# A change to a kernel

A Trainium2 kernel in Tile. Each change is traced through the code before it is run; then its result is given, and at the end why.

## The inputs

From the reference program:

~~~python
D_MODEL = 1024
BATCH = 1
SEQ = 512
DEPTH = 2
GRID_W = 64
N_MEM = 256
HEAD_DIM = 64
NA_HEADS = 6
NA_KH = 8
NA_KW = 16
DIL_PAIRS = ((128, 1), (512, 4), (2048, 16))
DIL_HEADS_PER_GROUP = 2
DIL_HEADS = 6
MEM_HEADS = 4
D_A = 384
D_B = 384
D_B_OUT = 128
D_M = 256
N_BRANCH = 3
D_IN = 3 * D_A + 3 * D_B + D_M + N_BRANCH * D_MODEL
D_FF = 2816
CONV_W = 3
Q_BLOCK = 128
RMS_EPS = 1e-6
NEG_INF = -1e30
kernel_name = 'hybrid_na_dilated_mem_encoder'
_drawn_inputs = setup_inputs
def setup_inputs(seed: int = 0) -> dict:
    key = jax.random.key(seed)
    ks = jax.random.split(key, 20)
    f32 = jnp.float32
    def nrm(k, shape, scale):
        return jax.random.normal(k, shape, f32) * scale
    def gain(k, shape):
        return 1.0 + 0.05 * jax.random.normal(k, shape, f32)
    return {
        'x': nrm(ks[0], (BATCH, SEQ, D_MODEL), 1.0),
        'mem': nrm(ks[1], (BATCH, N_MEM, D_MODEL), 1.0),
        'mem_norm_g': gain(ks[2], (D_MODEL,)),
        'g_pre_mix': gain(ks[3], (DEPTH, D_MODEL)),
        'w_in': nrm(ks[4], (DEPTH, D_MODEL, D_IN), D_MODEL ** -0.5),
        'rpb_na': nrm(ks[5], (DEPTH, NA_HEADS, 2 * NA_KH - 1, 2 * NA_KW - 1), 0.5),
        'w_mem_kv': nrm(ks[6], (DEPTH, D_MODEL, 2 * D_M), D_MODEL ** -0.5),
        'b_gate': nrm(ks[7], (DEPTH, N_BRANCH, D_MODEL), 0.1),
        'w_br_a': nrm(ks[8], (DEPTH, D_A, D_MODEL), D_A ** -0.5),
        'w_br_b': nrm(ks[9], (DEPTH, D_B_OUT, D_MODEL), D_B_OUT ** -0.5),
        'w_br_m': nrm(ks[10], (DEPTH, D_M, D_MODEL), D_M ** -0.5),
        'w_out': nrm(ks[11], (DEPTH, D_MODEL, D_MODEL), D_MODEL ** -0.5),
        'g_post_mix': gain(ks[12], (DEPTH, D_MODEL)),
        'g_pre_ffn': gain(ks[13], (DEPTH, D_MODEL)),
        'w_up': nrm(ks[14], (DEPTH, D_MODEL, 2 * D_FF), D_MODEL ** -0.5),
        'conv_w': nrm(ks[15], (DEPTH, CONV_W, 2 * D_FF), CONV_W ** -0.5),
        'conv_b': nrm(ks[16], (DEPTH, 2 * D_FF), 0.02),
        'w_down': nrm(ks[17], (DEPTH, D_FF, D_MODEL), D_FF ** -0.5),
        'g_post_ffn': gain(ks[18], (DEPTH, D_MODEL)),
    }
def setup_inputs(seed=0):
    import zlib
    import numpy as np
    out = dict(_drawn_inputs(seed))
    spreads = {}
    factors = {}
    for name, (base, spread) in spreads.items():
        noise = np.random.default_rng([zlib.crc32(name.encode()), seed]).standard_normal(out[name].shape)
        drawn = base * np.exp(spread * noise) if base else spread * noise
        out[name] = __import__('jax').numpy.asarray(drawn.astype(out[name].dtype))
    for name, factor in factors.items():
        out[name] = (out[name] * factor).astype(out[name].dtype)
    return out
~~~

## The kernel

This version passes the check below. Parts that the changes do not touch are left out, as marked.

~~~python
import heapq
import concourse.bass as bass
import concourse.tile as tile
from concourse import mybir
from concourse._compat import with_exitstack
F32 = mybir.dt.float32
F32R = mybir.dt.float32r
AF = mybir.ActivationFunctionType
ALU = mybir.AluOpType
AX = mybir.AxisListType
D_MODEL = 1024
SEQ = 512
GRID_W = 64
N_MEM = 256
NA_HEADS = 6
MEM_HEADS = 4
D_FF = 2816
KD = D_MODEL // 128
NIN = 44
NFF = D_FF // 128
RMS_EPS = 1e-6
# ... lines 22 to 39 stand in the diff
        self.clk, self.seq = 0.0, 0
        self.jobs, self.waiting, self.flags = [], [], set()
        self.prev, self.busy = None, False
    def pe(self, inst, cost):
        ins = inst.ins
        if self.prev is not None:
            self.tc.add_manual_dep(ins, self.prev.name, ORDER, reason="issue order")
        self.prev = ins
        self.clk += cost
    def spawn(self, gen, delay=0.0):
        self.seq += 1
        heapq.heappush(self.jobs, (self.clk + delay, self.seq, gen))
    def _step(self):
        due, _, gen = heapq.heappop(self.jobs)
        self.clk = max(self.clk, due)
# ... lines 55 to 59 left out
        if isinstance(got, str):
            if got in self.flags:
                self.spawn(gen)
            else:
                self.waiting.append((got, gen))
# ... lines 65 to 69 left out
    def give(self, flag):
        self.flags.add(flag)
        for f, gen in [w for w in self.waiting if w[0] == flag]:
            self.spawn(gen)
        self.waiting = [w for w in self.waiting if w[0] != flag]
    def need(self, *flags):
        for f in flags:
            while f not in self.flags:
                self._step()
class Counted:
    def __init__(self, engine, wv, fixed, rate):
        self.engine, self.wv, self.fixed, self.rate, self.t = engine, wv, fixed, rate, 0.0
    def __getattr__(self, name):
        op = getattr(self.engine, name)
        def issue(*args, **kw):
            out = kw["out"] if "out" in kw else args[0]
            n = 1
            for d in out.shape[1:]:
                n *= d
            self.t = max(self.t, self.wv.clk) + self.fixed + n * self.rate
            return op(*args, **kw)
        return issue
@with_exitstack
def tile_hybrid_encoder(ctx, tc, xT, memT, memg, vecs, rpb, w_in, w_kv, w_bra, w_brb, w_brm,
                        w_out, w_up, w_down, c_ident, c_mask, c_tab0, c_tab1, out):
    nc = tc.nc
# ... lines 96 to 103 stand in the diff
    ps_s = ctx.enter_context(tc.tile_pool(name="ps_s", bufs=2, space=bass.MemoryType.PSUM))
    ps_t = ctx.enter_context(tc.tile_pool(name="ps_t", bufs=2, space=bass.MemoryType.PSUM))
    ps_o = ctx.enter_context(tc.tile_pool(name="ps_o", bufs=1, space=bass.MemoryType.PSUM))
    uid, last_copy, last_act, crit, last_lo = [0], [None], [None], [None], {}
    wv = Woven(tc)
    def nm(s):
        uid[0] += 1
# ... lines 111 to 118 stand in the diff
        return tp.tile(list(shape), F32, tag="y", name=nm("y"), bufs=8)
    def small(tag, bufs, shape=(128, 256)):
        return tp.tile(list(shape), F32, tag=tag, name=nm(tag), bufs=bufs)
    def smalls(n=2):
        return sp.tile([128, n], F32, tag="st", name=nm("st"))
    def mmbank(shape=(128, 512)):
        return ps_mm.tile(list(shape), F32, tag="mm", name=nm("mm"))
    def sbank(shape=(128, 512)):
        return ps_s.tile(list(shape), F32, tag="s", name=nm("s"))
    def tbank(shape=(128, 512)):
        return ps_t.tile(list(shape), F32, tag="pt", name=nm("pt"))
    def obank(p=64):
        return ps_o.tile([p, 512], F32, tag="o", name=nm("o"))
    def f32(ap):
        return ap.bitcast(F32)
# ... lines 134 to 161 stand in the diff
    tab0 = const.tile([128, 2, 515], F32, name="tab0")
    tab1 = const.tile([128, 2, 256], F32, name="tab1")
    def behind(ins, other):
        if other is not None and ins is not other:
            tc.add_manual_dep(ins, other.name, ORDER, reason="issue order")
# ... lines 167 to 175 stand in the diff
            split(raw, hi, lo, eng)
            behind(last_copy[0], after)
            return [(hi[:, k, :], lo[:, k, :]) for k in range(K)]
        n = 512 // C
        w = []
        for k in range(0, K, n):
            c = min(n, K - k)
            hi, lo = slot(F32R, (128, c, C)), slot(F32R, (128, c, C))
            split(raw[:, k:k + c, :], hi, lo, eng)
            w += [(hi[:, i, :], lo[:, i, :]) for i in range(c)]
        return w
    def mm(ps, a, b, first, last, cost):
# ... lines 188 to 194 stand in the diff
    def transposes(ps, srcs):
        for i, s in enumerate(srcs):
            wv.pe(nc.tensor.transpose(ps[:, 128 * i:128 * i + 128], s, ident), 0.11)
    def linear(ps, w, rhs, cols=FULL, c0=0, k0=0, total=None):
        n = len(w)
        total = total or n
        for k in range(n):
            mm3(ps, [t[:, c0:c0 + 128] for t in w[k]], [t[:, cols] for t in rhs[k0 + k]],
                k0 + k == 0, k0 + k == total - 1, cols.stop - cols.start)
            wv.tick()
    def mm_stacked(ps, q, kh, kl, n):
        cost = n / 2400.0
        mm(ps, q, kh, True, False, cost)
        mm(ps, q, kl, False, True, cost)
    def part(hi, lo, src, scale):
        if scale is None:
            split(src, hi, lo)
# ... lines 212 to 214 left out
    def stack_split(ps, tiles, scale=None, pv=lambda t: t, tv=lambda t: t):
        for t, row in zip(tiles, (0, 64)):
            part(tv(t[row:row + 64]), tv(t[64 - row:128 - row]), pv(ps[row:row + 64]), scale)
    def twice_split(ps, his, los, scale=None, eng=None):
        for hi, lo, row in zip(his, los, (0, 64)):
            own, other = slice(row, row + 64), slice(64 - row, 128 - row)
            part(hi[own], lo[own], ps[own], scale)
            eng.tensor_copy(hi[other], hi[own])
            eng.tensor_copy(lo[other], lo[own])
# ... lines 224 to 226 left out
        ps = tbank()
# ... lines 228 to 231 left out
    def transpose_split(srcs, slot=big):
        ps = tbank()
# ... lines 234 to 237 left out
    def sumsq_add(acc, src, first, slot=None, eng=None):
        if first:
            ACT.activation(acc, src, AF.Square)
        else:
            n = acc.shape[-1]
            sq = slot((128, 256)) if slot else small("sq2", 4) if n == 256 else small("sq", 1, (128, 512))
            ACT.activation(sq, src, AF.Square)
            (eng or V).tensor_add(acc, acc, sq)
    def acctile():
        return small("acc", 2, (128, 512))
    def rstd_job(accs, n, box):
        nb = n // 128
        bank = tbank((128, n + nb))
        pr, pt = bank[:, 0:n], bank[:, n:n + nb]
        for i, a in enumerate(accs):
            for b in range(nb):
                mm(pt[:, b:b + 1], a[:, 128 * b:128 * b + 128], mean, i == 0 and b == 0,
                   i == len(accs) - 1 and b == nb - 1, 0.11)
# ... lines 256 to 308 stand in the diff
        for k in range(KD):
            t = slot(F32R, (128, 2, N_MEM))
            normed(raws[k], mg[:, k:k + 1], box[0], t[:, 0, :], t[:, 1, :])
            hm.append((t[:, 0, :], t[:, 1, :]))
        yield 1.2
        wv.give(f"mem{l}")
    def mem_v_job(l, vT, vm):
        yield 1.2
        pt = sbank((128, 2, 128))
        transposes(pt.rearrange("p a b -> p (a b)"), [vT[:, 128 * j:128 * j + 128] for j in range(2)])
        t = big(F32R, (128, 2, 2, 2, 64))
# ... lines 320 to 329 stand in the diff
                t, u = big(F32R, (128, 2, N_MEM)), big(F32R, (128, 2, N_MEM))
                twice_split(ps, (t[:, 0, :], t[:, 1, :]), (u[:, 0, :], u[:, 1, :]), None, MDUP)
                km.append((t, u))
            else:
                vT = big(F32, (128, 256))
                ACT.copy(vT, ps)
                wv.spawn(mem_v_job(l, vT, vm))
# ... lines 337 to 343 stand in the diff
        n = len(hs)
        ws, pss = grp
        for i in range(0, len(ws), 2):
            for k in range(n):
                rhs = [t[:, half] for t in hs[k]]
                for w, ps in zip(ws[i:i + 2], pss[i:i + 2]):
                    mm3(ps[:, cols or half], w[k], rhs, k == 0, k == n - 1, 256)
                wv.tick()
    def proj(l, m, hs, after=None):
        w = weights(w_in[l, m], KD, 128, after=after)
        ps = mmbank()
        linear(ps, w, hs)
        return ps
    def v_split(srcs):
        ps = tbank((128, 2, 2, 2, 64))
# ... lines 359 to 365 left out
    def mm_values(po, v, p, cols, first, last, n, view=lambda t: t):
        cost = n / 2400.0
        for i in ((1, 0) if last else (0, 1)):
            if i == 0:
                mm(cols(po), v.rearrange("p a b -> p (a b)"), view(p[0]), first, last, cost)
            else:
                mm(cols(po[0:64]), v[:, 0, :], view(p[1]), False, False, cost)
    def out_split(po, hi, lo, view=lambda t: t):
        split(view(po[0:64]), hi, lo)
        V.tensor_add(lo, view(po[64:128]), f32(lo))
    def v_job(vT, vs, flag, transpose=v_split):
        yield ready(LAT_V)
        vs.append(transpose([vT[:, 128 * j:128 * j + 128] for j in range(4)]))
        yield 1.5
        wv.give(flag)
    def softmax_rows(P, S, negmax):
        den = smalls(1)
        ACT.activation(P, S, AF.Exp, bias=negmax, scale=-1.0, accum_out=den)
        V.reciprocal(den, den)
# ... lines 385 to 409 stand in the diff
        return bass.AP(ap.tensor, ap.offset, [list(ap.ap[0]), [16, 2], [64, 8], [1, 16]])
    def a_bias(l, h):
        n01, n2r = ytile((128, 2, 256)), ytile((128, 2, 256))
        raw = n2r[:, 1, :]
        behind(nc.gpsimd.dma_start(out=raw, in_=rpb[l, h]).ins, last_lo.get(G))
        neg = (n01[:, 0, :], n01[:, 1, :], n01[:, 1, :], n2r[:, 0, :])
        for c, n in ((0, neg[0]), (1, neg[1]), (2, neg[3])):
            nc.gpsimd.tensor_sub(n, mask[:, c, :], raw)
        return neg
    def a_head_job(l, h, qkv, neg, oa):
        qs, ks, vs = qkv
        pr, row = h // 2, 64 * (h % 2)
        q, k, kl = qs[pr][h % 2], ks[pr][h % 2], ks[pr][2 + h % 2]
        P = []
        for bp in range(2):
            s = sbank((128, 2, 256))
# ... lines 426 to 438 left out
        c0, c1 = slice(0, 128), slice(128, 256)
        t0 = transpose_split([P[0][:, c0], P[3][:, c1], P[0][:, c1], P[1][:, c0]])
        yield ready(LAT_T2)
        t1 = transpose_split([P[1][:, c1], P[2][:, c0], P[2][:, c1], P[3][:, c0]])
        yield ready(LAT_T)
        po = obank(128)
        four = lambda t: t.rearrange("p (b q) -> p b q", b=4)
        order = ((0, t0, 0, lambda t: four(t)[:, 0:4:3, :]), (2, t1, 0, lambda t: t[:, 128:384]),
                 (1, t0, 256, lambda t: t[:, 0:256]), (3, t1, 256, lambda t: t[:, 256:512]))
        for i, (j, t, off, cols) in enumerate(order):
            mm_values(po, vs[pr][j][h % 2], [u[:, off:off + 256] for u in t], cols, i == 0, i == 3, 256,
                      (lambda u: u.rearrange("p (b q) -> p b q", b=2)) if j == 0 else (lambda u: u))
        if h % 2 == 0:
            oa.append((big(), big()))
        dh, dl = oa[pr]
        out_split(po, a_block(dh[row:row + 64, :]), a_block(dl[row:row + 64, :]),
                  lambda t: four(t).rearrange("p b (i c) -> p b i c", i=8))
        yield 1.5
        wv.give(f"oa{l}.{h}")
    def b_cls(ap):
# ... lines 459 to 490 stand in the diff
        row = 64 * sl
        P, S1 = [], ytile((128, 2, 256))
        for c2 in range(2):
            r = 2 * cp + c2
            rsl = slice(128 * r, 128 * r + 128)
            S = ytile()
            s0 = sbank()
            mm_stacked(s0, qs[0][sl][:, rsl], ks[0][sl], ks[0][2 + sl], 512)
            m0, m1 = smalls(1), smalls(1)
            V.tensor_tensor_reduce(out=S, in0=s0, in1=tab0[:, sl, 3 - r:515 - r],
                                           op0=ALU.add, op1=ALU.min, accum_out=m0, scale=1.0, scalar=3e38)
            s1 = sbank((128, 2, 128))
            for g in (1, 2):
                mm1(s1[:, g - 1, :], qs[g][sl][:, rsl], ks[g][:, rsl], True, True, 128)
            V.tensor_tensor_reduce(out=S1[:, c2, :], in0=s1.rearrange("p a b -> p (a b)"), in1=tab1[:, sl, :],
                                           op0=ALU.add, op1=ALU.min, accum_out=m1, scale=1.0, scalar=3e38)
            V.tensor_tensor(out=m0, in0=m0, in1=m1, op=ALU.min)
# ... lines 508 to 518 left out
        for i in range(3):
            tt.append((transpose_copy if i == 2 else transpose_split)(
                [P[c2][2 * i + a] for a in range(2) for c2 in range(2)]))
            yield ready(LAT_T2) if i < 2 else ready(LAT_T)
        for kt in range(4):
# ... lines 524 to 528 left out
            for g in (1, 2):
                for c2 in range(2):
                    r = 2 * cp + c2
                    vsl = slice(128 * r + row, 128 * r + row + 64)
                    off = 256 * (g - 1) + 128 * c2
                    mm1(po[0:64, 128 * r:128 * r + 128], vs[g][:, vsl], tt[2][:, off:off + 128], False, False, 128)
        if cp == 1:
            dh, dl = ob
# ... lines 537 to 545 stand in the diff
        q, (kh, kl) = qm[pr][h % 2], km[pr]
        P = []
        for qp in range(2):
            s = sbank((128, 2, 256))
            for q2 in range(2):
                qsl = slice(128 * (2 * qp + q2), 128 * (2 * qp + q2) + 128)
                mm_stacked(s[:, q2, :], q[:, qsl], kh[:, h % 2, :], kl[:, h % 2, :], 256)
            m = smalls(2)
            V.tensor_reduce(out=m, in_=s, op=ALU.min, axis=AX.X)
            S = ytile((128, 2, 256))
            for q2 in range(2):
                softmax_rows(S[:, q2, :], s[:, q2, :], m[:, q2:q2 + 1])
                P.append(S[:, q2, :])
            yield LAT_QK if qp == 0 else ready(LAT_SM)
# ... lines 560 to 572 left out
    def attention_job(l, qkva, qkvb, qm, km, vm, oa, ob, om):
        neg = a_bias(l, 0)
        for h in range(NA_HEADS):
            yield f"va{l}.{h // 2}"
            nxt = a_bias(l, h + 1) if h + 1 < NA_HEADS else None
            wv.spawn(a_head_job(l, h, qkva, neg, oa))
            neg = nxt
            yield STEP_A
        for g in range(3):
            yield f"vb{l}.{g}"
        yield f"oa{l}.5"
        ob.append((ktile(), ktile()))
        for sl in range(2):
            po = obank(128)
            for cp in range(2):
                wv.spawn(b_job(l, sl, cp, qkvb, po, ob[0]))
                yield STEP_B
            yield f"ob{l}.{sl}"
        yield f"qm{l}"
# ... lines 592 to 602 stand in the diff
            V.tensor_mul(acc[m], psb, gs)
# ... lines 604 to 653 stand in the diff
            ACT.activation(sqs[k], x[k][:, half], AF.Square)
            if k % 2:
                V.tensor_add(sqs[k], sqs[k], sqs[k - 1])
# ... lines 657 to 780 stand in the diff
    ident = np.eye(128, dtype=f32)
    mask = np.empty((3, 128, 256), f32)
    for n, b in enumerate((0, 1, 3)):
        c = 16 * b + np.arange(16)
        kc = 16 * b - 8 + np.arange(32)
        start = np.clip(c - 8, 0, GRID_W - 16)[:, None]
        ok = (kc[None, :] >= start) & (kc[None, :] < start + 16)
        ok = np.broadcast_to(ok.reshape(1, 16, 2, 1, 16), (8, 16, 2, 8, 16)).reshape(128, 256)
# ... lines 789 to 803 left out
def _layout(inputs):
# ... lines 805 to 807 left out
    def tiles(w, c):
        d, n = w.shape[1:]
        return np.ascontiguousarray(w.reshape(L, d // 128, 128, n // c, c).transpose(0, 3, 2, 1, 4))
    def cols(v):
# ... lines 812 to 816 left out
    vec = np.concatenate([cols(g["g_pre_mix"]), cols(g["g_post_mix"]), cols(g["g_pre_ffn"]), cols(g["g_post_ffn"]),
# ... lines 818 to 823 left out
    a["w_in"] = tiles(g["w_in"], 128)
    a["w_kv"] = tiles(g["w_mem_kv"], 128)
    a["w_bra"] = tiles(g["w_br_a"], 128)
    a["w_brb"] = tiles(g["w_br_b"], 512)
    a["w_brm"] = tiles(g["w_br_m"], 256)
    a["w_out"] = tiles(g["w_out"], 128)
    a["w_up"] = tiles(g["w_up"], 128)
# ... lines 831 to 835 left out
def kernel(**inputs):
# ... lines 837 to 844 left out
    for name in _INS:
        a = laid[name]
        arrays[f"in_{name}_dram"] = a
        args.append(nc.dram_tensor(f"in_{name}_dram", a.shape, _mybir.dt.from_np(a.dtype), kind="ExternalInput").ap())
    args.append(nc.dram_tensor("out_0_dram", (128, KD, SEQ), F32, kind="ExternalOutput").ap())
# ... lines 850 to 854 left out
~~~

## The check

Each version is built for the chip and then run in the instruction-level simulator with its race detector on. The run must end, and the outputs must be finite and agree with the reference within bounds. A version can fail by a data race, a semaphore race, a deadlock, NaN or inf, wrong values, a read of memory that it has not written, or a refusal by the build. The simulator fills memory that was never written with NaN and refuses most reads of bytes that still belong to an earlier tile. Tile gives a tile its slot at its first write; tiles of one tag take their slots in the order in which the code first writes them, while other ready work may be reordered; a deadlock over slots is found when the kernel is built. The race detector takes semaphore waits and drains, with what follows from them, as order. Queue order serves between TensorE's matmuls and transposes, except in the row-tile case below; on another engine it does not order a compute instruction's write after an earlier compute instruction's read, whatever the distance. It also counts as data races, when nothing orders them, two engines on one PSUM bank and 32-partition quadrant, reads included; two matmuls from different row tiles of one tiling mode into one bank and quadrant; and two Pool instructions in which different Q7 cores both read or both write the same 16 partitions, the cores being counted from each operand's start partition. A wait on an engine's compute instruction covers its earlier compute instructions. Most reads of SBUF or PSUM bytes last written under another tensor's name are refused, padding included.

## Change 1, to the kernel above

~~~diff
--- before.py
+++ after.py
@@ -22,18 +22,14 @@
 BIG = 1e30
 HALVES = (slice(0, 256), slice(256, 512))
 FULL = slice(0, 512)
-FIRST = (0, 3, 6, 1, 4, 7)
+LEAD_IN, LEAD_UP = (0, 3, 6, 1), (0, 22, 1, 23)
 ORDER = mybir.DependencyInfo(mybir.DependencyClass.NoSync, mybir.DependencyReason.DATA)
 V_PRE, V_POST, V_PREF, V_POSTF, V_BG, V_CW, V_CB = 0, 8, 16, 24, 32, 56, 188
 V_N = 232
 LAT_QK, LAT_SM, LAT_T, LAT_V, LAT_T2 = 1.0, 4.5, 1.5, 2.0, 0.6
 STEP_A, STEP_B, STEP_M = 9.0, 9.0, 5.5
-SQG, LOG, GEN, KVE = {0: (), 1: ()}, {0: (), 1: ()}, 'GGVGVG', 'VVGG'
-SD1 = 4.0
 MARGIN = 0.3
-SB = True
 TAILG = (0, 2, 4, 6)
-KVD, GWD, NG, LAT1 = 7.3, 1.0, 2, 12.0
 class Woven:
     def __init__(self, tc):
         self.tc, self.nc = tc, tc.nc
@@ -96,8 +92,7 @@
     depth = w_in.shape[0]
     const = ctx.enter_context(tc.tile_pool(name="const", bufs=1))
     wp = ctx.enter_context(tc.tile_pool(name="wp", bufs=3))
-    mp = ctx.enter_context(tc.tile_pool(name="mp", bufs=32))
-    hp = ctx.enter_context(tc.tile_pool(name="hp", bufs=16))
+    mp = ctx.enter_context(tc.tile_pool(name="mp", bufs=48))
     tp = ctx.enter_context(tc.tile_pool(name="tp", bufs=2))
     sp = ctx.enter_context(tc.tile_pool(name="sp", bufs=12))
     ps_mm = ctx.enter_context(tc.tile_pool(name="ps_mm", bufs=3, space=bass.MemoryType.PSUM))
@@ -111,8 +106,6 @@
         return f"{s}_{uid[0]}"
     def big(dt=F32R, shape=(128, 512)):
         return mp.tile(list(shape), dt, tag="m", name=nm("m"))
-    def htile(dt=F32R, shape=(128, 512)):
-        return hp.tile(list(shape), dt, tag="h", name=nm("h"))
     def ktile(dt=F32R, shape=(128, 512)):
         return tp.tile(list(shape), dt, tag="ka", name=nm("ka"), bufs=12)
     def ytile(shape=(128, 512)):
@@ -134,28 +127,24 @@
     G = nc.gpsimd
     ACT, V = Counted(nc.scalar, wv, 0.1, 0.8e-3), Counted(nc.vector, wv, 0.065, 1.05e-3)
     DUP, MDUP = G, G
-    MSQ = G
     def ready(least):
         return max(least, max(ACT.t, V.t) - wv.clk + MARGIN)
     xs = [const.tile([128, 4, 512], F32, name=f"x{i}") for i in range(2)]
     x = [xs[k // 4][:, k % 4, :] for k in range(KD)]
-    def load_x(half):
-        for k in range(0, KD, 2):
+    vec = const.tile([128, depth, V_N], F32, name="vec")
+    nc.scalar.dma_start(out=vec, in_=vecs)
+    def load_x(half, ks=range(0, KD, 2)):
+        for k in ks:
             nc.sync.dma_start(out=xs[k // 4][:, k % 4:k % 4 + 2, half], in_=xT[:, k:k + 2, half])
-    load_x(HALVES[0])
     eps = const.tile([128, 1], F32, name="eps")
     nc.gpsimd.memset(eps, RMS_EPS)
     ACT.activation(smalls(1), eps, AF.Sqrt)
     mean = const.tile([128, 1], F32, name="mean")
     nc.gpsimd.memset(mean, 1.0 / D_MODEL)
-    ones = const.tile([128, 128], F32, name="ones")
-    nc.gpsimd.memset(ones, 1.0)
     zero = const.tile([128, 8], F32, name="zero")
     nc.gpsimd.memset(zero, 0.0)
     ident = const.tile([128, 128], F32, name="ident")
     nc.gpsimd.dma_start(out=ident, in_=c_ident)
-    vec = const.tile([128, depth, V_N], F32, name="vec")
-    nc.gpsimd.dma_start(out=vec, in_=vecs)
     mg = const.tile([128, KD], F32, name="mg")
     nc.gpsimd.dma_start(out=mg, in_=memg)
     mask = const.tile([128, 3, 256], F32, name="mask")
@@ -167,9 +156,15 @@
     def split(src, hi, lo, eng=None):
         last_copy[0] = ACT.copy(hi, src).ins
         last_lo[eng or V] = (eng or V).tensor_sub(lo, src, f32(hi)).ins
-    def weights(src, K, C, slot=None, eng=None, after=None):
-        raw = wp.tile([128, K, C], F32, tag="wraw", name=nm("wraw"))
-        nc.sync.dma_start(out=raw, in_=src)
+    def load_w(src, K, C, ks=None, raw=None):
+        if raw is None:
+            raw = wp.tile([128, K, C], F32, tag="wraw", name=nm("wraw"))
+        ks = ks or slice(0, K)
+        nc.sync.dma_start(out=raw[:, ks, :], in_=src[:, ks, :])
+        return raw
+    def weights(src, K, C, slot=None, eng=None, after=None, raw=None):
+        if raw is None:
+            raw = load_w(src, K, C)
         if slot is None:
             hi = wp.tile([128, K, C], F32R, tag="whi", name=nm("whi"), bufs=2)
             lo = wp.tile([128, K, C], F32R, tag="wlo", name=nm("wlo"), bufs=2)
@@ -188,7 +183,7 @@
         wv.pe(nc.tensor.matmul(ps, a, b, start=first, stop=last), cost)
     def mm3(ps, a, b, first, last, n=512):
         (ah, al), (bh, bl) = a, b
-        cost = max(n, 256) / 2400.0
+        cost = (max(n, 256) + 32) / 2400.0
         mm(ps, ah, bh, first, False, cost)
         mm(ps, ah, bl, False, False, cost)
         mm(ps, al, bh, False, last, cost)
@@ -256,53 +251,73 @@
         rs = smalls(nb)
         crit[0] = ACT.activation(rs, pt, AF.Sqrt, bias=eps, scale=1.0).ins
         V.reciprocal(rs, rs)
-        diag = small("h32", 4, (128, n))
+        yield 0.8
         for b in range(nb):
-            V.tensor_scalar_mul(diag[:, 128 * b:128 * b + 128], ident, rs[:, b:b + 1])
-        yield 1.2
-        mm(pr, ones, diag, True, True, n * 4 / 2400.0)
+            one = rs[:, b:b + 1]
+            wide = bass.AP(one.tensor, one.offset, [list(one.ap[0]), [0, 128]])
+            mm(pr[:, 128 * b:128 * b + 128], wide, ident, True, True, 0.22)
         box.append(pr)
     def normed(src, g, rs, hi, lo, eng=None):
-        h32 = small("h32", 4)
+        h32 = small("h32", 3)
         V.scalar_tensor_tensor(out=h32, in0=src, scalar=g, in1=rs, op0=ALU.mult, op1=ALU.mult)
         split(h32, hi, lo, eng)
-    def pre_norm_job(l, goff, acc, hs, i):
+    def raw_split(l, goff, k, cols, h):
+        g = vec[:, l, goff + k:goff + k + 1]
+        ACT.activation(h[0][:, cols], x[k][:, cols], AF.Copy, scale=g)
+        V.scalar_tensor_tensor(out=h[1][:, cols], in0=x[k][:, cols], scalar=g, in1=f32(h[0][:, cols]),
+                               op0=ALU.mult, op1=ALU.subtract)
+    def factor_job(l, goff, accs, i, R):
         half, box = HALVES[i], []
-        yield from rstd_job(acc if isinstance(acc, list) else [acc[:, half]], 256, box)
-        for k in range(KD):
-            normed(x[k][:, half], vec[:, l, goff + k:goff + k + 1], box[0], hs[k][0][:, half], hs[k][1][:, half],
-                   G if k in LOG[l > 0 and goff == V_PRE] else V)
-        crit[0] = last_copy[0]
-        yield 1.2
-        wv.give(f"h{l}.{goff}.{i}")
+        yield from rstd_job(accs, 256, box)
+        ACT.copy(R[:, half], box[0])
+        if i == 1:
+            yield 0.6
+            wv.give(f"R{l}.{goff}")
+    def rtile():
+        return tp.tile([128, 512], F32, tag="R", name=nm("R"), bufs=1)
+    def scaled(ps, R, scale=None):
+        y = ytile()
+        if scale is None:
+            V.tensor_mul(y, ps, R)
+        else:
+            V.scalar_tensor_tensor(out=y, in0=ps, scalar=scale, in1=R, op0=ALU.mult, op1=ALU.mult)
+        return y
     def post_norm_tile(l, goff, m, ps, og, acc, cols, first, acc_cols=None):
         sumsq_add(acc[:, acc_cols or cols], ps, first)
         ACT.activation(og[m][:, cols], ps, AF.Copy, scale=vec[:, l, goff + m:goff + m + 1])
-    def end_job(l, goff, og, acc, acc2, i, then, lat, more=()):
+    def end_job(l, goff, og, acc, i, nxt, lat, more=()):
         half, box = HALVES[i], []
         yield lat
         yield from rstd_job([acc[:, half]] + list(more), 256, box)
         for k in range(KD):
             V.tensor_mul(og[k][:, half], og[k][:, half], box[0])
-            (G if then is None and i and k in TAILG else V).tensor_add(x[k][:, half], x[k][:, half], og[k][:, half])
-            if acc2 is not None:
-                sumsq_add(acc2[:, half], x[k][:, half], k == 0, None, G if k in SQG[goff == V_POSTF] else V)
+            (G if nxt is None and i and k in TAILG else V).tensor_add(x[k][:, half], x[k][:, half], og[k][:, half])
+            if nxt is None:
+                nc.sync.dma_start(out=out[:, k, half], in_=x[k][:, half])
             else:
-                nc.sync.dma_start(out=out[:, k, half], in_=x[k][:, half])
-        if then is not None:
-            yield 9.0
-            yield from then(i)
+                raw_split(nxt[0], nxt[1], k, half, nxt[2][k])
+            if k == 0:
+                first = max(ACT.t, V.t)
+        if nxt is None:
+            return
+        yield max(0.5, first - wv.clk + MARGIN)
+        wv.give(f"h{nxt[0]}.{nxt[1]}.{i}")
+        acc2 = nxt[4]
+        for k in range(KD):
+            sumsq_add(acc2[:, half], x[k][:, half], k == 0)
+        yield ready(1.0)
+        yield from factor_job(nxt[0], nxt[1], [acc2[:, half]], i, nxt[3])
     def h_tiles():
-        return [(htile(), htile()) for _ in range(KD)]
+        return [(big(), big()) for _ in range(KD)]
     def mem_norm_job(l, hm, slot):
         raws = []
         for k2 in range(KD // 2):
             t = slot(F32, (128, 2, N_MEM))
             nc.scalar.dma_start(out=t, in_=memT[:, 2 * k2:2 * k2 + 2, :])
             raws += [t[:, 0, :], t[:, 1, :]]
-        acc = small("h32", 4)
+        acc = small("h32", 3)
         for k in range(KD):
-            sumsq_add(acc, raws[k], k == 0, None, MSQ if l else V)
+            sumsq_add(acc, raws[k], k == 0)
         yield 14.0
         box = []
         yield from rstd_job([acc], N_MEM, box)
@@ -320,10 +335,10 @@
         split(pt.rearrange("p a (b d) -> p a b d", b=2), t[:, :, :, 0, :], t[:, :, :, 1, :])
         vm.append(t)
         wv.give(f"vm{l}.{len(vm)}")
-    def mem_kv(l, hm, km, vm, pre=()):
+    def mem_kv(l, hm, km, vm):
         wv.need(f"mem{l}")
         for m in range(4):
-            w = pre[m] if pre else weights(w_kv[l, m], KD, 128)
+            w = weights(w_kv[l, m], KD, 128)
             ps = mmbank((128, N_MEM))
             linear(ps, w, hm, slice(0, N_MEM))
             if m < 2:
@@ -337,7 +352,7 @@
     def group_weights(srcs, engs):
         return [weights(s, KD, 128, big, e) for s, e in zip(srcs, engs)]
     def group_banks():
-        return [mmbank(), mmbank(), sbank(), sbank(), obank(128), tbank()]
+        return [sbank(), sbank(), obank(128), mmbank()]
     def run_group(grp, hs, half, flag, cols=None):
         if flag:
             wv.need(flag)
@@ -385,25 +400,26 @@
         V.tensor_scalar_mul(P, P, den)
     def a_block(ap):
         return ap.rearrange("p (i b c) -> p b i c", i=8, b=4)
-    def a_q(ps, qkv):
+    def a_q(ps, R, qkv):
         tiles = (big(), big())
-        stack_split(ps, tiles, None, a_block, lambda t: t.rearrange("p (b i c) -> p b i c", b=4, i=8))
+        stack_split(scaled(ps, R), tiles, None, a_block, lambda t: t.rearrange("p (b i c) -> p b i c", b=4, i=8))
         qkv[0].append(tiles)
-    def a_k(ps, qkv):
+    def a_k(ps, R, qkv):
         kk = [ktile(F32R, (128, 528)) for _ in range(4)]
         for t in kk:
             nc.gpsimd.tensor_copy(t[:, 0:8], zero)
             nc.gpsimd.tensor_copy(t[:, 520:528], zero)
         inner = [t[:, 8:520] for t in kk]
-        twice_split(ps, inner[:2], inner[2:], -0.125, DUP)
+        twice_split(scaled(ps, R, -0.125), inner[:2], inner[2:], None, DUP)
         qkv[1].append(kk)
-    def a_v(ps, qkv, flag):
+    def a_v(ps, R, qkv, flag):
         vT = small("sq", 1, (128, 512))
-        ps3 = ps.rearrange("p (r c) -> p r c", r=8)
+        ps3, R3 = (t.rearrange("p (r c) -> p r c", r=8) for t in (ps, R))
         vv = vT.rearrange("p (j r c) -> p j r c", j=4, r=8)
-        ACT.copy(vv[:, 1:4], ps3[:, :, 8:56].rearrange("p r (j c) -> p j r c", j=3))
-        V.tensor_copy(vv[:, 0, :, 8:16], ps3[:, :, 0:8])
-        V.tensor_copy(vv[:, 0, :, 0:8], ps3[:, :, 56:64])
+        mid = [t[:, :, 8:56].rearrange("p r (j c) -> p j r c", j=3) for t in (ps3, R3)]
+        V.tensor_mul(vv[:, 1:4], *mid)
+        V.tensor_mul(vv[:, 0, :, 8:16], ps3[:, :, 0:8], R3[:, :, 0:8])
+        V.tensor_mul(vv[:, 0, :, 0:8], ps3[:, :, 56:64], R3[:, :, 56:64])
         wv.spawn(v_job(vT, qkv[2], flag))
     def kwin(t, b):
         ap = t[:, 16 * b:16 * b + 480]
@@ -459,32 +475,33 @@
         return ap.rearrange("p (j r) -> p r j", r=4)
     def r3(t):
         return t.rearrange("p (r j) -> p r j", r=4)
-    def b_q(g, ps, qkv):
+    def b_q(g, ps, R, qkv):
+        y = scaled(ps, R, -0.125)
         if g > 0:
             tiles = (big(F32), big(F32))
             for t, row in zip(tiles, (0, 64)):
                 G.memset(t[64 - row:128 - row, :], 0.0)
-                ACT.activation(r3(t[row:row + 64]), b_cls(ps[row:row + 64]), AF.Copy, scale=-0.125)
+                ACT.copy(r3(t[row:row + 64]), b_cls(y[row:row + 64]))
             qkv[0].append(tiles)
             return
         tiles = (big(), big())
-        stack_split(ps, tiles, -0.125, b_cls, r3)
+        stack_split(y, tiles, None, b_cls, r3)
         qkv[0].append(tiles)
-    def b_k(g, ps, qkv):
+    def b_k(g, ps, R, qkv):
         if g > 0:
             t = big(F32)
-            ACT.copy(r3(t), b_cls(ps))
+            V.tensor_mul(r3(t), b_cls(ps), b_cls(R))
             qkv[1].append(t)
             return
         kk = [big() for _ in range(4)]
-        twice_split(ps, kk[:2], kk[2:], None, DUP)
+        twice_split(scaled(ps, R), kk[:2], kk[2:], None, DUP)
         qkv[1].append(kk)
-    def b_v(g, ps, qkv, flag):
+    def b_v(g, ps, R, qkv, flag):
         vT = small("sq", 1, (128, 512))
         if g == 0:
-            ACT.copy(vT, ps)
+            V.tensor_mul(vT, ps, R)
         else:
-            ACT.copy(r3(vT), b_cls(ps))
+            V.tensor_mul(r3(vT), b_cls(ps), b_cls(R))
         wv.spawn(v_job(vT, qkv[2], flag, transpose_copy if g else v_split))
     def b_job(l, sl, cp, qkv, po, ob):
         qs, ks, vs = qkv
@@ -537,9 +554,9 @@
             out_split(po, b_cls(dh[row:row + 64, :]), b_cls(dl[row:row + 64, :]), r3)
             yield 1.5
             wv.give(f"ob{l}.{sl}")
-    def m_q(ps, qm):
+    def m_q(ps, R, qm):
         tiles = (ktile(), ktile())
-        stack_split(ps, tiles, -0.125)
+        stack_split(scaled(ps, R, -0.125), tiles)
         qm.append(tiles)
     def m_head_job(l, h, qm, km, vm, om):
         pr, row = h // 2, 64 * (h % 2)
@@ -592,11 +609,11 @@
         for h in range(MEM_HEADS):
             wv.spawn(m_head_job(l, h, qm, km, vm, om))
             yield STEP_M
-    def gated(l, br, m, hs, wbr, c0, ob, acc):
+    def gated(l, br, m, hs, R, wbr, c0, ob, acc):
         psg = proj(l, 20 + 8 * br + m, hs)
-        gs = ytile()
+        gs = scaled(psg, R)
         c = V_BG + 8 * br + m
-        last_act[0] = ACT.activation(gs, psg, AF.Sigmoid, bias=vec[:, l, c:c + 1], scale=1.0).ins
+        last_act[0] = ACT.activation(gs, gs, AF.Sigmoid, bias=vec[:, l, c:c + 1], scale=1.0).ins
         psb = mmbank()
         linear(psb, wbr, ob, FULL, c0)
         if br == 0:
@@ -604,50 +621,54 @@
         else:
             V.tensor_mul(gs, psb, gs)
             (V if br == 2 and m >= 6 else G).tensor_add(acc[m], acc[m], gs)
-    def conv(l, m, ps):
-        y = ytile()
+    def conv(l, m, ps, R):
+        u, y = scaled(ps, R), ytile()
         col = lambda o: vec[:, l, o + m:o + m + 1]
-        ACT.activation(y, ps, AF.Identity, bias=col(V_CB), scale=col(V_CW + 44))
-        V.scalar_tensor_tensor(out=y[:, 1:512], in0=ps[:, 0:511], scalar=col(V_CW), in1=y[:, 1:512],
+        ACT.activation(y, u, AF.Identity, bias=col(V_CB), scale=col(V_CW + 44))
+        V.scalar_tensor_tensor(out=y[:, 1:512], in0=u[:, 0:511], scalar=col(V_CW), in1=y[:, 1:512],
                                        op0=ALU.mult, op1=ALU.add)
-        V.scalar_tensor_tensor(out=y[:, 0:511], in0=ps[:, 1:512], scalar=col(V_CW + 88), in1=y[:, 0:511],
+        V.scalar_tensor_tensor(out=y[:, 0:511], in0=u[:, 1:512], scalar=col(V_CW + 88), in1=y[:, 0:511],
                                        op0=ALU.mult, op1=ALU.add)
         return y
-    def sublayer_end(l, goff, w_of, rhs, n_half, then, lat=(1.4, 1.8), mid=None):
+    def sublayer_end(l, goff, w_of, rhs, n_half, nxt, fill=()):
         with tc.issue_after(last_act[0]):
             ACT.activation(smalls(1), eps, AF.Sqrt)
         og = [ytile() for _ in range(KD)]
         acc = acctile()
-        acc2 = acctile() if then is not None else None
         n0 = KD - n_half
         total = len(rhs)
-        def one(m, ps, parts, cols, first):
-            k0 = 0
-            for w in parts:
+        fill = list(fill)
+        for m in range(n0):
+            ps, k0 = mmbank(), 0
+            for w in w_of(m, None):
                 w = w()
-                linear(ps, w, rhs, cols, 0, k0, total)
+                linear(ps, w, rhs, FULL, 0, k0, total)
                 k0 += len(w)
-            post_norm_tile(l, goff, m, ps, og, acc, cols, first)
-        for m in range(n0):
-            one(m, mmbank(), w_of(m, None), FULL, m == 0)
+            post_norm_tile(l, goff, m, ps, og, acc, FULL, m == 0)
+            if m > 0 and fill:
+                fill.pop(0)()
         ws = {m: [p() for p in w_of(m, m - n0)] for m in range(n0, KD)}
-        if mid is not None:
-            mid()
         more = []
         for i, half in enumerate(HALVES):
             order = list(range(n0, KD) if i == 0 else range(KD - 1, n0 - 1, -1))
             while order:
-                n = 2 if n0 == 0 and i == 0 and len(order) == KD else 1
-                pair, order = order[:n], order[n:]
-                pss = [(sbank if SB and n0 == 0 and m % 2 else mmbank)((128, 256)) for m in pair]
-                run_group(([sum(ws[m], []) for m in pair], pss), rhs, half, None, slice(0, 256))
-                for m, ps in zip(pair, pss):
-                    if then is None and i and not order:
-                        more.append(small("sq2", 4))
-                        post_norm_tile(l, goff, m, ps, og, more[0], half, True, slice(0, 256))
-                    else:
-                        post_norm_tile(l, goff, m, ps, og, acc, half, n0 == 0 and len(order) + len(pair) == KD and m == pair[0])
-            wv.spawn(end_job(l, goff, og, acc, acc2, i, None if then is None else (lambda i: then(acc2, i)), lat[i], more))
+                m = order.pop(0)
+                ps = mmbank((128, 256))
+                run_group(([sum(ws[m], [])], [ps]), rhs, half, None, slice(0, 256))
+                if nxt is None and i and not order:
+                    more.append(small("sq2", 4))
+                    post_norm_tile(l, goff, m, ps, og, more[0], half, True, slice(0, 256))
+                else:
+                    post_norm_tile(l, goff, m, ps, og, acc, half, False)
+            wv.spawn(end_job(l, goff, og, acc, i, nxt, (1.4, 1.8)[i], more))
+    held = []
+    def evacuate(flag, fn):
+        held.append((flag, fn))
+        release()
+    def release(most=99):
+        while held and (held[0][0] in wv.flags or len(held) > most):
+            wv.need(held[0][0])
+            held.pop(0)[1]()
     def first_squares(half):
         sqs = [ytile((128, 256)) for _ in range(KD)]
         for k in range(KD):
@@ -657,124 +678,125 @@
             if k in (3, 5):
                 V.tensor_add(sqs[k], sqs[k], sqs[k - 2])
         return sqs[5::2]
-    hs = h_tiles()
-    wv.spawn(pre_norm_job(0, V_PRE, first_squares(HALVES[0]), hs, 0))
-    gw = group_weights([w_in[0, m] for m in FIRST[:2]], (V, G))
+    hs, R = h_tiles(), rtile()
+    raws = []
+    load_x(HALVES[0], (0,))
+    for m in LEAD_IN[:2]:
+        raws.append(load_w(w_in[0, m], KD, 128, slice(0, 4)))
+    load_x(HALVES[0], (2,))
+    for m, raw in zip(LEAD_IN, raws):
+        load_w(w_in[0, m], KD, 128, slice(4, 8), raw)
+    load_x(HALVES[0], (4, 6))
+    gw = []
+    for k in range(KD):
+        raw_split(0, V_PRE, k, HALVES[0], hs[k])
+        if k == 0:
+            gw += [weights(None, KD, 128, big, V, raw=raw) for raw in raws]
+    wv.give(f"h0.{V_PRE}.0")
+    raws = [load_w(w_in[0, m], KD, 128) for m in LEAD_IN[2:3]]
     load_x(HALVES[1])
-    wv.need(f"h0.{V_PRE}.0")
-    with tc.issue_after(last_copy[0]):
-        sqs = first_squares(HALVES[1])
-    wv.spawn(pre_norm_job(0, V_PRE, sqs, hs, 1), SD1)
-    gw += group_weights([w_in[0, m] for m in FIRST[2:]], (V, G, V, G))
+    raws += [load_w(w_in[0, m], KD, 128) for m in LEAD_IN[3:]]
+    gw += [weights(None, KD, 128, big, V, raw=raws[0])]
+    for k in range(KD):
+        raw_split(0, V_PRE, k, HALVES[1], hs[k])
+    wv.give(f"h0.{V_PRE}.1")
+    gw += [weights(None, KD, 128, big, V, raw=raws[1])]
+    for i in range(2):
+        wv.spawn(factor_job(0, V_PRE, first_squares(HALVES[i]), i, R), (13.0, 20.0)[i])
     for t, c in ((mask, c_mask), (tab0, c_tab0), (tab1, c_tab1)):
         nc.sync.dma_start(out=t, in_=c)
-    hm = []
-    wv.spawn(mem_norm_job(0, hm, big), 6.0)
-    km, vm = [], []
     for l in range(depth):
+        hm, km, vm = [], [], []
+        wv.spawn(mem_norm_job(l, hm, big), 22.0)
         pss = group_banks()
         for i in range(2):
             run_group((gw, pss), hs, HALVES[i], f"h{l}.{V_PRE}.{i}")
         fence = crit[0]
-        if l == 0:
-            mem_kv(l, hm, km, vm)
         qkva, qkvb, qm, oa, ob, om = ([], [], []), ([], [], []), [], [], [], []
         wv.spawn(attention_job(l, qkva, qkvb, qm, km, vm, oa, ob, om))
+        flag, n = f"R{l}.{V_PRE}", 0
         for pr in range(3):
             for i, evac in enumerate((a_q, a_k, a_v)):
-                ps = pss[3 * pr + i] if pr < 2 else proj(l, 3 * i + pr, hs, fence if i < 2 else None)
-                evac(ps, qkva, *([f"va{l}.{pr}"] if i == 2 else []))
+                if n == 6:
+                    mem_kv(l, hm, km, vm)
+                ps = pss[n] if n < len(pss) else proj(l, 3 * i + pr, hs, fence if n < 6 else None)
+                n += 1
+                evacuate(flag, lambda evac=evac, ps=ps, more=[f"va{l}.{pr}"] if i == 2 else []: evac(ps, R, qkva, *more))
+                if n > len(pss):
+                    release(5)
+        wv.need(flag)
+        release()
         for g in range(3):
             if g > 0:
                 wv.need(f"oa{l}.{2 * g - 1}")
-            b_q(g, proj(l, 9 + g, hs), qkvb)
-            b_k(g, proj(l, 12 + g, hs), qkvb)
-            b_v(g, proj(l, 15 + g, hs), qkvb, f"vb{l}.{g}")
+            b_q(g, proj(l, 9 + g, hs), R, qkvb)
+            b_k(g, proj(l, 12 + g, hs), R, qkvb)
+            b_v(g, proj(l, 15 + g, hs), R, qkvb, f"vb{l}.{g}")
         wv.need(f"oa{l}.5")
         for i in range(2):
-            m_q(proj(l, 18 + i, hs), qm)
+            m_q(proj(l, 18 + i, hs), R, qm)
         wv.give(f"qm{l}")
         acc = [None] * KD
         for m in range(KD):
             if m == 4:
                 wv.need(f"ob{l}.1")
             acc[m] = big(F32)
-            gated(l, 0, m, hs, weights(w_bra[l, m], 3, 128, big), 0, oa, acc)
+            gated(l, 0, m, hs, R, weights(w_bra[l, m], 3, 128, big), 0, oa, acc)
         for m in range(KD):
             if m % 4 == 0:
                 wb = weights(w_brb[l, m // 4], 1, 512, big)
-            gated(l, 1, m, hs, wb, 128 * (m % 4), ob, acc)
+            gated(l, 1, m, hs, R, wb, 128 * (m % 4), ob, acc)
         wv.need(*[f"om{l}.{h}" for h in range(MEM_HEADS)])
         ms = []
         for m in range(KD):
             if m % 2 == 0:
                 wb = weights(w_brm[l, m // 2], 2, 256, big)
-            gated(l, 2, m, hs, wb, 128 * (m % 2), om, acc)
+            gated(l, 2, m, hs, R, wb, 128 * (m % 2), om, acc)
             hi, lo = big(), big()
             split(acc[m], hi, lo)
             ms.append((hi, lo))
-        up = (0, 22, 1, 23, 2, 24)
-        WOUT = (ktile, ktile, None, None, big)
-        hs = h_tiles()
-        sublayer_end(l, V_POST, lambda m, i: [lambda: weights(w_out[l, m], KD, 128, WOUT[min(i, 4)])],
-                     ms, 8, lambda a, i, l=l, hs=hs: pre_norm_job(l, V_PREF, a, hs, i))
-        gw = group_weights([w_up[l, m] for m in up], (G,) * 6)
-        pss = group_banks()
+        hs, R, gw = h_tiles(), rtile(), []
+        sublayer_end(l, V_POST, lambda m, i: [lambda: weights(w_out[l, m], KD, 128, None if i is None else ktile)],
+                     ms, 2, (l, V_PREF, hs, R, acctile()),
+                     [lambda m=m: gw.extend(group_weights([w_up[l, m]], (V,))) for m in LEAD_UP])
+        pss = dict(zip(LEAD_UP, group_banks()))
         for i in range(2):
-            run_group((gw, pss), hs, HALVES[i], f"h{l}.{V_PREF}.{i}")
-        fs, fence, n = [], crit[0], 0
-        for j in range(NFF):
-            ys = []
-            for half in range(2):
-                m = j + NFF * half
-                if m in up:
-                    ps = pss[up.index(m)]
-                else:
-                    n += 1
-                    w = weights(w_up[l, m], KD, 128, after=fence if n <= 2 else None)
-                    ps = mmbank()
-                    linear(ps, w, hs)
-                ys.append(conv(l, m, ps))
+            run_group((gw, list(pss.values())), hs, HALVES[i], f"h{l}.{V_PREF}.{i}")
+        fs, fence, n, flag = [], crit[0], 0, f"R{l}.{V_PREF}"
+        def mixed(j, p0, p1):
+            ys = [conv(l, j + NFF * i, p, R) for i, p in enumerate((p0, p1))]
             last_act[0] = ACT.activation(ys[0], ys[0], AF.Gelu_apprx_tanh).ins
             V.tensor_mul(ys[0], ys[0], ys[1])
             hi, lo = (big if j < 16 else ktile)(), (big if j < 16 else ktile)()
             split(ys[0], hi, lo)
             fs.append((hi, lo))
+        for j in range(NFF):
+            pair = []
+            for m in (j, j + NFF):
+                if m in pss:
+                    pair.append(pss[m])
+                else:
+                    n += 1
+                    w = weights(w_up[l, m], KD, 128, after=fence if n <= 2 else None)
+                    pair.append(mmbank())
+                    linear(pair[-1], w, hs)
+            evacuate(flag, lambda j=j, pair=pair: mixed(j, *pair))
+            if j >= 2:
+                release(0)
         def w_of(m, i):
             return [lambda p0=p0, pn=pn: weights(w_down[l, m, :, p0:p0 + pn, :], pn, 128,
-                                                 htile if i is not None and (i == 1 or p0 == 16) else None)
+                                                 big if i is not None and (i == 1 or p0 == 16) else None)
                     for p0, pn in ((0, 8), (8, 8), (16, 6))]
         if l == depth - 1:
             sublayer_end(l, V_POSTF, w_of, fs, 2, None)
             while wv.jobs:
                 wv._step()
         else:
-            hm, km, vm = [], [], []
-            wv.spawn(mem_norm_job(l + 1, hm, htile))
-            box, pre = [], []
-            def then(a, i, l=l, box=box):
-                if i == 0:
-                    box.extend(h_tiles())
-                return pre_norm_job(l + 1, V_PRE, a, box, i)
-            gw = []
-            def kv_ahead(l=l, pre=pre, gw=gw):
-                pre.append(weights(w_kv[l + 1, 0], KD, 128, htile))
-                yield KVD
-                for i in (1, 2, 3):
-                    yield 0.9
-                    pre.append(weights(w_kv[l + 1, i], KD, 128, big, G if KVE[i] == 'G' else V))
-                wv.give(f"kv{l + 1}")
-                for m in range(NG):
-                    yield GWD
-                    gw.extend(group_weights([w_in[l + 1, FIRST[m]]], [G if GEN[m] == 'G' else V]))
-                wv.give(f"gw{l + 1}")
-            sublayer_end(l, V_POSTF, w_of, fs, 1, then, (1.4, LAT1), lambda: wv.spawn(kv_ahead()))
-            wv.need(f"kv{l + 1}")
-            mem_kv(l + 1, hm, km, vm, pre)
-            wv.need(f"gw{l + 1}")
-            gw += group_weights([w_in[l + 1, m] for m in FIRST[NG:]], [G if e == 'G' else V for e in GEN[NG:]])
-            wv.need(f"h{l + 1}.{V_PRE}.0")
-            hs = box
+            gw, R = [], rtile()
+            lead = [lambda m=m: gw.extend(group_weights([w_in[l + 1, m]], (V,))) for m in LEAD_IN]
+            hs = h_tiles()
+            sublayer_end(l, V_POSTF, w_of, fs, 1, (l + 1, V_PRE, hs, R, acctile()), lead[:3])
+            lead[3]()
 def _consts():
     import numpy as np
     f32 = np.float32
~~~

### Trace

1. The diff, hunk by hunk.
- Constants: `LEAD_IN`, `LEAD_UP` replace `FIRST`; tuning names go.
- Pools: `mp` goes 32→48, `hp` (16) goes.
- Setup: `vec` loads on the scalar queue, `ones` goes, `load_x` takes `ks`; `load_w` is new.
- `rstd_job`: a step-0 stationary operand replaces `diag`. `raw_split`, `factor_job`, `R` (tag "R", bufs 1) and `scaled` are new; normalisation moves behind the matmul.
- `end_job` writes unnormalised `hs`; `group_banks` has 4 banks; the evacuations take `R`.
- `held`/`evacuate`/`release` defer PSUM reads; lead-in, FFN and layer transition are rewritten.

2. SBUF total, bytes per partition, padded to 32.
- const: x 16384, eps/mean/zero/mg 128, ident 512, vec 1856, mask 3072, tab0 4128, tab1 2048 = 28128.
- wp: 3×4096 + 4×4096 = 28672. mp: 48×2048 = 98304.
- tp: y 16384, ka 12×2112 = 25344, sq 2048, sq2 4096, acc 4096, h32 3072, R 2048 = 57088. sp: 12×32 = 384.
- The sum is 212576. The Trainium skill gives 224 KiB less 16 KiB scratch on trn2, 212992. It fits with a few hundred bytes over, for the printed tags.

3. Is the broadcast right? `wide` is `rs[:, b]` with step 0 and count 128, stationary; `ident` moves. Out[i,j] = Σp rs[p]·ident[p,j] = rs[j], the row broadcast that `ones`·`diag` gave. Both operands are F32 in SBUF. The second matmul's `start=True` clears bits of the bank; the skill's PSUM page says bits are cleared, not data, so columns 0–127 keep their values. `pt` (256–257) was read by the Sqrt ACTIVATE before; Tile orders that same-bank pair.

4. Algebra. `raw_split` gives hi = round(x·g), lo = x·g − hi. The projection is linear, so multiplying its columns by `R` restores the norm. `a_k` keeps −0.125 in `scaled`; `b_q` has it in `y` for all g, and the later `ACT.copy` and `stack_split(..., None` add none. `m_q` likewise. `a_v` multiplies the three parts by matching slices of `R`. `conv` shifts `u` after scaling, and the gate is scaled before its bias. All agree.

5. Operands. In `stack_split` the source is now SBUF: `tensor_sub(lo, src, f32(hi))` reads src and hi both from partition `row` (0 or 64), one quadrant; only lo lies elsewhere. `a_v`'s `tensor_mul` has three free dims, as does `out_split`'s `tensor_add`. No Pool instruction gained a PSUM operand.

6. Order of the lead group. LEAD_IN (0,3,6,1) must match `3*i+pr` for n=0..3: (pr0,i0)=0, 3, 6, (pr1,i0)=1. It matches; n=4 projects 4. For LEAD_UP, `zip` maps 0, 22, 1, 23 to the four banks, and j=0,1 find them in `pss`.

7. Startup reads. `load_x` with (0,), (2,), (4,6) covers k=0..7 of half 0; half 1 uses the whole range. `load_w` fills slices 0:4 and 4:8 of the first two raws before `weights` splits them. wraw has 3 slots: two raws, then LEAD_IN[2], then LEAD_IN[3], whose DMA waits for a raw split earlier in the code. No unwritten bytes are read.

8. Can held banks starve `ps_mm` (3)? The group takes one, n=4 and n=5 take two more. At n=5 held reaches 6, `release(5)` calls `need(flag)` and drains before `mem_kv` asks for a bank. In the FFN, m=23 holds one and j=2 takes two; `release(0)` then drains before j=3. The R job uses only `tbank`, which no held entry owns. Closed.

9. Is `sq` (bufs 1) overrun when two `a_v` are released together? vT2's write would stand before vT1's transposes in code. Those transposes depend on vT1 and earlier PE work, not on vT2; other ready work may pass the waiting write. `mem_kv`'s third bank may wait on vT2's write, but v_job 1 enters the PE order within the first projections. In layer 0 the R flag arrives near 22 against a run end near 23, so the case hardly arises. No cycle.

10. Tag "m", 48 slots of 2 KiB.
- Start: hs 16 + gw 4×4 = 32; memory raws 4 and hm 8 make 44.
- `mem_kv` with a head running: hs 16, hm 8, q 4, v about 4 (`v_split` is left out), km/vm/vT at most 7, t0/t1 4, oa 2 = 45.
- Output projection: ms 16 + gw 16 + new hs 16 = 48, as w_out uses wp or ktile. The old hs, oa and branch weights have had their last read.
- FFN: hs 16 + fs 32 = 48; j≥16 goes to ktile, 12 slots.
- Layer 0 down: fs 32 + three lead weights 12 + w_down chunk 4 = 48, then `end_job` wants 16 more for hs.

11. Follows the last line. In half 1 each k costs 0.36. Assuming tick runs jobs that are due (its lines are left out), the job starts at 0.36, resumes at 1.80, again at 3.10, after k=7. Eight fs pairs have been read, freeing 16: again 48. Should it come earlier, hs writes (ScalarE, VectorE) would wait on PE reads of fs that do not depend on hs, so there is still no cycle. `lead[3]` follows. Layer 1 down: fs 32 + w_down 4+12 = 48.

12. Tag "R" (1): each new R is first written in a factor job after the previous R's last reader: all `gated` precede the output projection, and `release(0)` at j=21 empties held before the down projection. Tag "y" (8): og's eight tiles are read by the end of `end_job` 1, before flag h.1; `a_bias`, `scaled` and `conv` come after that. In `first_squares`, two tiles of half 0 stay while half 1 needs about three at a time. Tag "acc": acc and acc2 fill two slots, and both free before the next pair.

13. Races. Every new access is a Tile access on a tile or an AP over a tile's tensor, so Tile emits the waits. `crit[0]` and `last_copy` name earlier instructions, so the NoSync edges run backwards only.

14. Weighing. No fault was found. The riskiest new demand is the merged pool, filled to exactly 48 at several points; `LEAD_IN`'s `lead[:3]` and `ktile` for j≥16 hold it there. Next is the step-0 stationary operand, whose sum step 3 closes. The forecast is that the version passes, with leftover risk in slot timing and the few hundred spare bytes.

Verdict before the run: it passes the check (chance of passing: 77 in 100).

### Result

The version passed the check. It also gave the right result on a Trainium2 chip.

## Why change 1 passed

A near version read memory that it had not written, or went out of bounds:

~~~text
RuntimeError: Attempt to read data for sbuf tensor x0_82 (id: 6) accessed memory that's uninitialized
~~~

From that version to this one:

~~~diff
--- before.py
+++ after.py
@@ -681,4 +681,5 @@
     hs, R = h_tiles(), rtile()
     raws = []
+    load_x(HALVES[0], (0,))
     for m in LEAD_IN[:2]:
         raws.append(load_w(w_in[0, m], KD, 128, slice(0, 4)))
~~~

The startup read of `x` is the place the near run shows breaking. `raw_split(0, V_PRE, k, HALVES[0], hs[k])` reads `x[k][:, cols]` for k = 0 to 7, and `load_x` moves two k per DMA into `xs[k // 4][:, k % 4:k % 4 + 2, half]`. The passing version calls `load_x(HALVES[0], (0,))`, `(2,)` and `(4, 6)`, so k = 0,1, 2,3 and 4–7 are all written before the `raw_split` loop. `load_x(HALVES[1])`, with the default `range(0, KD, 2)`, covers the other half before its loop.

The near version lacks only `load_x(HALVES[0], (0,))`. Then `xs[0][:, 0:2, 0:256]` has no writer, and `raw_split` at k = 0 reads it; the message names `x0_82`, the tile made with `name=f"x{i}"` for i = 0. Tile orders a read behind writes that exist; it cannot supply a missing load. The rule, from the message and the check, is that for most reads the bytes read must have been written, and last written under the same tensor's name. The instruction that met it first is likely the `ACT.activation` in `raw_split` at k = 0; the message does not name it.

The trace in hindsight. Step 7 decided it: it counted `load_x` over (0,), (2,), (4,6) as k=0..7 before the split.

Step 10's output projection line does not name the `acc[m]` tiles, which also have tag "m", but `split(acc[m], hi, lo)` reads each for the last time before `sublayer_end` is called, so its sum of 48 stands. Step 2 recounts to 212576.

Steps 10 and 11 rest partly on left-out lines (`v_split`, `transpose_split`, tick). The pass settles the slot and space doubts of steps 2, 9 and 10; the chip run supports step 3's broadcast.

To carry over. When one whole-tensor load is cut into pieces interleaved with other loads, list the index ranges of all pieces and check that together they cover every range the first consumer loop reads.
